# A change to a kernel

A Trainium2 kernel in Tile for eight cores. Each change is traced through the code before it is run; then its result is given, and at the end why.

## The inputs

From the reference program:

~~~python
D_MODEL = 1024
BATCH = 1
SEQ = 256
DEPTH = 2
CTX_LEN = 256
GRID_W = 64
Q_BLOCK = 128
ROPE_BASE = 10000.0
NORM_EPS = 1e-6
MLA_HEADS = 8
MLA_NOPE = 64
MLA_ROPE = 32
MLA_V = 64
Q_LORA = 256
KV_LORA = 128
MLA_WIDTH = MLA_HEADS * MLA_V
CONV_CH = 512
CONV_WIDTH = 31
DIFF_HEADS = 4
DIFF_HD = 64
DIFF_WIDTH = DIFF_HEADS * 2 * DIFF_HD
N_BRANCH = 3
IN_SPLITS = (Q_LORA, KV_LORA, MLA_ROPE, 2 * CONV_CH, DIFF_WIDTH, DIFF_WIDTH, DIFF_WIDTH, N_BRANCH * D_MODEL)
IN_COLS = Q_LORA + KV_LORA + MLA_ROPE + 2 * CONV_CH + 3 * DIFF_WIDTH + N_BRANCH * D_MODEL
N_GROUPS = 4
EXPERTS_PER_GROUP = 8
N_EXPERTS = N_GROUPS * EXPERTS_PER_GROUP
TOP_K_IN_GROUP = 2
EXPERT_FF = 256
kernel_name = 'hybrid_mla_conformer_diffattn_hmoe_block'
~~~

The reference program's inputs, by name, type and shape, before any split over the cores:

~~~text
x: bfloat16 [1, 256, 1024]
c: bfloat16 [1, 1024]
ctx: bfloat16 [1, 256, 1024]
c_ctx: bfloat16 [1024]
w_ada: bfloat16 [2, 1024, 6144]
b_ada: bfloat16 [2, 6144]
norm1_g: bfloat16 [2, 1024]
w_in: bfloat16 [2, 1024, 6048]
q_norm_g: bfloat16 [2, 256]
w_uq: bfloat16 [2, 256, 768]
kv_norm_g: bfloat16 [2, 128]
w_ukv: bfloat16 [2, 128, 1024]
conv_w: bfloat16 [2, 31, 512]
conv_b: bfloat16 [2, 512]
conv_ln_g: bfloat16 [2, 512]
conv_ln_b: bfloat16 [2, 512]
lam_q1: bfloat16 [2, 64]
lam_k1: bfloat16 [2, 64]
lam_q2: bfloat16 [2, 64]
lam_k2: bfloat16 [2, 64]
diff_subln_g: bfloat16 [2, 128]
w_o_mla: bfloat16 [2, 512, 1024]
w_o_conv: bfloat16 [2, 512, 1024]
w_o_diff: bfloat16 [2, 512, 1024]
w_out: bfloat16 [2, 1024, 1024]
norm2_g: bfloat16 [2, 1024]
w_rg: bfloat16 [2, 1024, 4]
b_rg: bfloat16 [2, 4]
w_re: bfloat16 [2, 1024, 32]
b_re: bfloat16 [2, 32]
w_gate: bfloat16 [2, 32, 1024, 256]
w_up: bfloat16 [2, 32, 1024, 256]
w_down: bfloat16 [2, 32, 256, 1024]
final_g: bfloat16 [1024]
~~~

## The kernel

This version passes the check below. Parts that the changes do not touch are left out, as marked.

~~~python
import math
import numpy as np
from concourse import mybir
import concourse.bass as bass
F32 = mybir.dt.float32
BF = mybir.dt.bfloat16
FH = mybir.dt.float16
I32 = mybir.dt.int32
ACT = mybir.ActivationFunctionType
ALU = mybir.AluOpType
AX = mybir.AxisListType
GROUPS = [list(range(8))]
EPS = 1e-6
# ... lines 14 to 26 left out
def _tables():
# ... lines 28 to 37 left out
    sind = np.concatenate([np.sin(d), -np.sin(d)], 0)
    rope_d = np.stack([cosd, sind], 1).astype(np.float32)
    rope_a = np.zeros((48, 2, 256), np.float32)
    rope_a[0:16, 0], rope_a[32:48, 0] = np.cos(a), np.cos(a)
    rope_a[0:16, 1], rope_a[32:48, 1] = np.sin(a), -np.sin(a)
    rope_k = np.zeros((8, 48, 2, 64), np.float32)
# ... lines 44 to 46 left out
    sel = np.zeros((8, 32, 4, 128), np.float16)
# ... lines 48 to 50 left out
    return rope_d, rope_a, rope_k, sel
def kernel(tc, ins, outs):
    nc = tc.nc
# ... lines 54 to 60 stand in the diff
    sel_d = nc.inline_tensor(sel_np)
    from contextlib import ExitStack
    with ExitStack() as st:
# ... lines 64 to 72 stand in the diff
                if n > 1024:
# ... lines 74 to 88 stand in the diff
                cc.wait_inc(cc.sems[0], inc, acquire=[dst])
        def a2a(dst, src, pattern):
# ... lines 91 to 139 stand in the diff
        V.tensor_copy(v64[:], tpp2[:])
        lamp = cst.tile([64, 4], F32, name="lamp")
        V.tensor_tensor(lamp[:, 0:2], v64[:, 48:50], v64[:, 50:52], op=ALU.mult)
        V.tensor_tensor(lamp[:, 2:4], v64[:, 52:54], v64[:, 54:56], op=ALU.mult)
        lps = ps([128, 4])
        T.matmul(lps[:], ones[0:64, :], lamp[:], start=True, stop=True)
        lame = cst.tile([128, 4], F32, name="lame")
        S.activation(lame[:], lps[:], ACT.Exp)
        nlam = cst.tile([128, 2], F32, name="nlam")
        V.tensor_tensor(nlam[:], lame[:, 2:4], lame[:, 0:2], op=ALU.subtract)
# ... lines 150 to 171 stand in the diff
        ropek = cst.tile([48, 2, 64], F32, name="ropek")
        selh = cst.tile([32, 4, 128], FH, name="selh")
        def load_tables():
            SY.dma_start(out=roped, in_=roped_d[:, :, :])
# ... lines 176 to 190 stand in the diff
            aps = ps([128, 6, 4])
            for j in range(6):
                for k in range(8):
                    T.matmul(aps[:, j, :], wada[l][j // 2][:, k, (j % 2) * 128 : (j % 2) * 128 + 128], cs[:, k, :, :], start=(k == 0), stop=(k == 7))
            asb = sm.tile([128, 6, 4], F32, name="asb")
            V.tensor_copy(asb[:], aps[:])
            own = sm.tile([128, 2, 6], F32, name="aown")
            for s in range(2):
                V.tensor_tensor(own[:, s, :], asb[:, :, s], asb[:, :, 2 + s], op=ALU.add)
                o = off["bada"] + l * 6
                V.tensor_tensor(own[:, s, :], own[:, s, :], vec[:, o : o + 6], op=ALU.add)
            allc = one.tile([128, 8, 12], F32, name=f"adag{l}")
            gather(allc[:], own[:].rearrange("p s j -> p (s j)"), "R p f -> S p R f")
            ada = one.tile([128, 2, 48], F32, name=f"ada{l}")
            for s in range(2):
                V.tensor_copy(ada[:, s, :].rearrange("p (r j) -> p r j", r=8), allc[:, :, s * 6 : s * 6 + 6])
            av = ada[:].rearrange("p s (q k) -> p s q k", q=6)
            res = {}
            for nm, q, g in (("1", 1, "n1"), ("2", 4, "n2")):
                sc = one.tile([128, 2, 8], F32, name=f"sc{l}{nm}")
                gv = vec[:, off[g] + 8 * l : off[g] + 8 * l + 8]
                V.scalar_tensor_tensor(sc[:], av[:, :, q, :], 1.0, bc(gv, 1, [128, 2, 8]), op0=ALU.add, op1=ALU.mult)
                res["sc" + nm] = sc[:]
            res["sh1"], res["g1"], res["sh2"], res["g2"] = (av[:, :, q, :] for q in (0, 2, 3, 5))
            return res
        def kst(ap, ns):
            return ap[:, 0:ns, :].rearrange("p s k -> p k s").unsqueeze(3).to_broadcast([128, 8, ns, 32])
        def norm_mod(xt, n, ns, sc, sh, name):
            sq = wk.tile([128, 8, n], F32, name="sq")
            S.activation(sq[:], xt, ACT.Square)
# ... lines 221 to 227 stand in the diff
            V.tensor_tensor(hv, hv, kst(sc, ns), op=ALU.mult)
            V.tensor_tensor(hv, hv, kst(sh, ns), op=ALU.add)
            return h
        def split(hi, lo, src, eng=None):
            S.copy(hi, src)
            V.tensor_tensor(lo, src, hi, op=ALU.subtract)
        W = [dict(), dict()]
        def load_proj(l):
            w = W[l]
            wi = ins["w_in"][l]
            kp = lambda ap: ap.rearrange("(k p) c -> p k c", p=128)
            w["s"] = wp.tile([128, 8, 416], BF, name="w_s")
            SY.dma_start(out=w["s"][:], in_=kp(wi[:, 0:416]))
            w["kr"] = wp.tile([128, 8, 48], BF, name="w_kr")
            PL.memset(w["kr"][:], 0.0)
            PL.tensor_copy(w["kr"][:, :, 0:16], w["s"][:, :, 384:400])
            PL.tensor_copy(w["kr"][:, :, 32:48], w["s"][:, :, 400:416])
            w["glu"] = wp.tile([128, 8, 128], BF, name="w_glu")
            SY.dma_start(out=w["glu"][:, :, 0:64], in_=kp(wi[:, bass.ds(pid * 64 + C_GLU, 64)]))
            SY.dma_start(out=w["glu"][:, :, 64:128], in_=kp(wi[:, bass.ds(pid * 64 + (C_GLU + 512), 64)]))
            w["qk"] = wp.tile([128, 8, 128], BF, name="w_qk")
            SY.dma_start(out=w["qk"][:, :, 0:64], in_=kp(wi[:, bass.ds(pid * 64 + C_DQ, 64)]))
            SY.dma_start(out=w["qk"][:, :, 64:128], in_=kp(wi[:, bass.ds(pid * 64 + C_DK, 64)]))
            w["dv"] = wp.tile([128, 8, 128], BF, name="w_dv")
            SY.dma_start(out=w["dv"][:], in_=kp(wi[:, bass.ds((pid // 2) * 128 + C_DV, 128)]))
            w["uq"] = wp.tile([128, 2, 112], BF, name="w_uq")
            PL.memset(w["uq"][:], 0.0)
            uq = ins["w_uq"][l]
            SY.dma_start(out=w["uq"][:, :, 0:80], in_=kp(uq[:, bass.ds(pid * 96, 80)]))
            SY.dma_start(out=w["uq"][:, :, 96:112], in_=kp(uq[:, bass.ds(pid * 96 + 80, 16)]))
            w["ukv"] = wp.tile([128, 128], BF, name="w_ukv")
            SY.dma_start(out=w["ukv"][:], in_=ins["w_ukv"][l][:, bass.ds(pid * 128, 128)])
            cw = wp.tile([31, 128], BF, name="w_cv")
            for i in range(2):
                SY.dma_start(out=cw[:, i * 64 : (i + 1) * 64], in_=ins["conv_w"][l][:, bass.ds(pid * 64, 64)])
            cps = ps([128, 32], BF)
            T.transpose(cps[:, 0:31], cw[:], identb[0:31, 0:31])
            cwt = wp.tile([128, 31], F32, name="cwt")
            V.tensor_copy(cwt[:], cps[:, 0:31])
            dg = wp.tile([128, 31, 128], BF, name="dg")
            for t in range(31):
                PL.tensor_scalar(dg[:, t, :], identb[:], cwt[:, t : t + 1], None, op0=ALU.mult)
# ... lines 270 to 282 stand in the diff
            w["r"] = wp.tile([128, 8, 36], F32, name="w_rf")
            PL.tensor_copy(w["r"][:], wr[:])
            br = wp.tile([1, 36], BF, name="b_r")
            SY.dma_start(out=br[:, 0:4], in_=ins["b_rg"][l : l + 1, :])
# ... lines 287 to 300 stand in the diff
        for t_ in cown:
            PL.memset(t_[:], 0.0)
        t2k = cst.tile([48, 64], F32, name="t2k")
# ... lines 304 to 310 stand in the diff
            h = norm_mod(xt, 64, 2, ada["sc1"], ada["sh1"], "h")
            hown = wk.tile([128, 2, 8, 64], FH, name="hown")
# ... lines 313 to 318 stand in the diff
                for i in range(16):
                    k, a = i // 2, i % 2
                    lw = w["s"][:, k, c * 128 : c * 128 + 128] if c < 3 else w["kr"][:, k, :]
                    T.matmul(cps[0:m, c, :], lw, hown[:, a, k, :], start=(i == 0), stop=(i == 15))
            csq = wk.tile([128, 3, 64], F32, name="csq")
            S.activation(csq[:], cps[:, 0:3, :], ACT.Square)
            ssp = ps([128, 2, 64])
# ... lines 326 to 335 stand in the diff
                rc = rr[:, 0:64] if c < 2 else rr[:, 64:128]
                V.scalar_tensor_tensor(cn[:, c, :], cps[:, c, :], vec[:, gi : gi + 1], rc, op0=ALU.mult, op1=ALU.mult)
            co = cown[l]
            split(co[:, 0, 0:3, :], co[:, 1, 0:3, :], cn[:, 0:3, :])
# ... lines 340 to 342 left out
            V.tensor_tensor(cn[0:48, 3, :], cn[0:48, 3, :], t2k[:], op=ALU.add)
            split(co[0:48, 0, 3, :], co[0:48, 1, 3, :], cn[0:48, 3, :])
            cG = g8.tile([128, 8, 2, 4, 64], FH, name="cG", tag="g8")
            gather(cG[:].rearrange("p r a k t -> p r (a k t)"), co[:].rearrange("p a k t -> p (a k t)"), "R p f -> S p R f")
            gps = ps([128, 8, 64])
            for i in range(16):
# ... lines 349 to 357 stand in the diff
            if l == 0:
                for s in range(2):
                    src = uu[:, :, 32 * s : 32 * s + 32]
                    hi = up[64 * s : 64 * s + 64, 0, 15:271].rearrange("p (r j) -> p r j", j=32)
                    lo = up[64 * s : 64 * s + 64, 1, 15:271].rearrange("p (r j) -> p r j", j=32)
                    V.tensor_copy(hi, src)
                    hi0 = hi
                    if s == 1:
                        h0 = wk.tile([64, 8, 32], FH, name="uh0")
                        V.tensor_copy(h0[:], src)
                        hi0 = h0[:]
                    V.tensor_tensor(lo, src, hi0, op=ALU.subtract)
            else:
                uhl = wk.tile([64, 2, 256], FH, name="uhl")
                src = uu[:, :, 0:32]
                hi = uhl[:, 0, :].rearrange("p (r j) -> p r j", j=32)
                lo = uhl[:, 1, :].rearrange("p (r j) -> p r j", j=32)
                V.tensor_copy(hi, src)
                V.tensor_tensor(lo, src, hi, op=ALU.subtract)
                V.tensor_copy(up[0:64, :, 15:158], uhl[:, :, 0:143])
                V.tensor_copy(up[64:128, :, 0:143], uhl[:, :, 113:256])
            vps = ps([128, 256])
            for t in range(31):
                for a in range(2):
                    T.matmul(vps[:, 0:nt], w["dg"][:, t, :], up[:, a, t : t + nt], start=(t == 0 and a == 0), stop=(t == 30 and a == 1))
# ... lines 383 to 392 stand in the diff
            for i in range(16):
                k, a = i // 2, i % 2
                T.matmul(qkps[:], w["qk"][:, k, :], hG[:, :, a, k, :], start=(i == 0), stop=(i == 15))
            dq = wk.tile([64, 2, 256], F32, name="dq")
            dk = wk.tile([64, 2, 256], F32, name="dk")
            for dst, b in ((dq, 0), (dk, 64)):
                for s in range(2):
                    if s == 1 and dst is dq and l == 1:
                        continue
                    S.copy(dst[:, s, :].rearrange("p (r j) -> p r j", j=32), qkps[b : b + 64, :, 32 * s : 32 * s + 32])
                t2 = wk.tile([64, 256], F32, name="t2d")
                V.tensor_tensor(t2[32:64, :], dst[0:32, 0, :], roped[0:32, 1, :], op=ALU.mult)
# ... lines 405 to 411 stand in the diff
                T.matmul(dvp[:], w["dv"][:, k, :], hG[:, :, a, k, :], start=(i == 0), stop=(i == 15))
            dvt = wk.tile([128, 2, 256], F32, name="dvt")
            for s in range(2):
                S.copy(dvt[:, s, :].rearrange("p (r j) -> p r j", j=32), dvp[:, :, 32 * s : 32 * s + 32])
# ... lines 416 to 422 stand in the diff
                T.matmul(qps[:], w["uq"][:, c, :], cG[:, :, a, c, :], start=(i == 0), stop=(i == 3))
            kps = ps([128, 8, 64])
            for a in range(2):
                T.matmul(kps[:], w["ukv"][:], cG[:, :, a, 2, :], start=(a == 0), stop=(a == 1))
            aq = wk.tile([112, 2, 256], F32, name="aq")
            ak = wk.tile([112, 2, 256], F32, name="ak")
            for s in range(ns):
                S.copy(aq[:, s, :].rearrange("p (r j) -> p r j", j=32), qps[:, :, 32 * s : 32 * s + 32])
            V.tensor_tensor(t2a[96:112, :], aq[64:80, 0, :], ropea[64:80, 1, :], op=ALU.mult)
            V.tensor_tensor(t2a[64:80, :], aq[96:112, 0, :], ropea[96:112, 1, :], op=ALU.mult)
            V.tensor_tensor(aq[64:112, 0, :], aq[64:112, 0, :], ropea[64:112, 0, :], op=ALU.mult)
            V.tensor_tensor(aq[64:112, 0, :], aq[64:112, 0, :], t2a[64:112, :], op=ALU.add)
            for s in range(2):
                S.copy(ak[0:64, s, :].rearrange("p (r j) -> p r j", j=32), kps[0:64, :, 32 * s : 32 * s + 32])
                V.tensor_tensor(ak[64:112, s, :].rearrange("p (r j) -> p r j", j=32), cG[0:48, :, 0, 3, 32 * s : 32 * s + 32], cG[0:48, :, 1, 3, 32 * s : 32 * s + 32], op=ALU.add)
            avt = wk.tile([128, 2, 256], F32, name="avt")
            for s in range(2):
                V.tensor_copy(avt[64:128, s, :].rearrange("p (r j) -> p r j", j=32), kps[64:128, :, 32 * s : 32 * s + 32])
# ... lines 441 to 495 stand in the diff
            cq2 = wk.tile([64, 8, To], F32, name="cq2")
            S.activation(cq2[:], cu[:], ACT.Square)
            lnp = ps([64, 2, To])
            for r in range(8):
                T.matmul(lnp[:, 0, :], ones[0:64, 0:64], cu[:, r, :], start=(r == 0), stop=(r == 7))
            for r in range(8):
                T.matmul(lnp[:, 1, :], ones[0:64, 0:64], cq2[:, r, :], start=(r == 0), stop=(r == 7))
            mean = sm.tile([64, To], F32, name="mean")
            V.tensor_scalar(mean[:], lnp[:, 0, :], 1.0 / 512, None, op0=ALU.mult)
            m2 = sm.tile([64, To], F32, name="m2")
# ... lines 506 to 530 stand in the diff
            V.scalar_tensor_tensor(dd[:], rv[:, :, 1, :], nlam[:, l : l + 1], rv[:, :, 0, :], op0=ALU.mult, op1=ALU.add)
            d2 = wk.tile([128, 4, To], F32, name="d2")
# ... lines 533 to 539 stand in the diff
            split(ob[:, 0, 8:12, :], ob[:, 1, 8:12, :], dd[:])
            put(rba[:], 4)
            yb = wk.tile([128, 8, To], F32, name="yb")
            for b, gi in ((0, 1), (1, 0), (2, 2)):
                yp = ps([128, 8, To])
                for m in range(8):
                    for i in range(8):
                        c, a = i // 2, i % 2
                        T.matmul(yp[:, m, :], w["o"][2 * b + c // 2][:, c % 2, 128 * m : 128 * m + 128], ob[:, a, 4 * b + c, :], start=(i == 0), stop=(i == 7))
                gv = rbg[:].rearrange("p r c t -> p (r c) t")[:, 8 * gi : 8 * gi + 8, :]
# ... lines 550 to 604 left out
            cbT = wk.tile([32, To], FH, name="cbT")
            V.tensor_copy(cbT[:], cbp[:])
            cbG = wk.tile([32, 8, To], FH, name="cbG")
            gather(cbG[:], cbT[:], "R p f -> S p R f")
            hid = g8.tile([128, 8, 8, To], FH, name="hid", tag="g8")
            for e in range(4):
                bp = ps([128, 8, To])
                T.matmul(bp[:], selh[:, e, :], cbG[:], start=True, stop=True)
                bcs = wk.tile([128, 8, To], F32, name="bcs")
                S.copy(bcs[:], bp[:])
                for f in range(2):
                    ap_ = ps([128, 8, To])
                    for k in range(8):
                        T.matmul(ap_[:], w["g"][e][:, k, 128 * f : 128 * f + 128], h2G[:, :, k, :], start=(k == 0), stop=(k == 7))
                    up_ = ps([128, 8, To])
# ... lines 620 to 626 stand in the diff
            rby = one.tile([128, 8, 8, To], FH, name="rby", tag="g16")
            for m in range(8):
                yp = ps([128, 8, To])
                for i in range(8):
                    T.matmul(yp[:], w["d"][i // 2][:, i % 2, 128 * m : 128 * m + 128], hid[:, i], start=(i == 0), stop=(i == 7))
                (V.tensor_copy if m % 2 else S.copy)(sby[:, :, m, :], yp[:])
            a2a(rby[:].rearrange("p r m t -> p r (m t)"), sby[:].rearrange("p r m t -> p r (m t)"), "R p S f -> S p R f")
            zp = ps([128, 8, To])
            for r in range(8):
                T.matmul(zp[:], identh[:], rby[:, r], start=(r == 0), stop=(r == 7))
            z = wk.tile([128, 8, To], F32, name="z")
            zv = z[:].rearrange("p k (s j) -> p k s j", s=ns)
            V.scalar_tensor_tensor(z[:], zp[:], 1.0 / HS, x1[:], op0=ALU.mult, op1=ALU.bypass) if False else V.tensor_scalar(z[:], zp[:], 1.0 / HS, None, op0=ALU.mult)
            V.tensor_tensor(zv, zv, kst(ada["g2"], ns), op=ALU.mult)
# ... lines 641 to 664 stand in the diff
        fo = wk.tile([32, 1024], BF, name="fo")
        for i in range(2):
            fp = ps([32, 4, 128])
            for k in range(4):
                T.transpose(fp[:, k, :], fh[:, 4 * i + k, :], ident[:])
            V.tensor_copy(fo[:, 512 * i : 512 * i + 512], fp[:].rearrange("p k d -> p (k d)"))
        fG = one.tile([32, 8, 1024], BF, name="fG", tag="g16")
        gather(fG[:], fo[:], "R p f -> S p R f")
        SY.dma_start(out=outs[0][0].rearrange("(r p) d -> p r d", p=32), in_=fG[:])
~~~

## The check

Each version is built for the chip and then run in the instruction-level simulator with its race detector on. The run must end, and the outputs must be finite and agree with the reference within bounds. A version can fail by a data race, a semaphore race, a deadlock, NaN or inf, wrong values, a read of memory that it has not written, or a refusal by the build. The simulator fills memory that was never written with NaN and refuses most reads of bytes that still belong to an earlier tile. Tile gives a tile its slot at its first write; tiles of one tag take their slots in the order in which the code first writes them, while other ready work may be reordered; a deadlock over slots is found when the kernel is built. The race detector takes semaphore waits and drains, with what follows from them, as order. Queue order serves between TensorE's matmuls and transposes, except in the row-tile case below; on another engine it does not order a compute instruction's write after an earlier compute instruction's read, whatever the distance. It also counts as data races, when nothing orders them, two engines on one PSUM bank and 32-partition quadrant, reads included; two matmuls from different row tiles of one tiling mode into one bank and quadrant; and two Pool instructions in which different Q7 cores both read or both write the same 16 partitions, the cores being counted from each operand's start partition. A wait on an engine's compute instruction covers its earlier compute instructions. Most reads of SBUF or PSUM bytes last written under another tensor's name are refused, padding included.

## Change 1, to the kernel above

~~~diff
--- before.py
+++ after.py
@@ -54,7 +54,8 @@
     V, S, T, PL, SY = nc.vector, nc.scalar, nc.tensor, nc.gpsimd, nc.sync
     pid = nc.sync.partition_id()
     rope_d_np, rope_a_np, rope_k_np, sel_np = _tables()
-    ident_d = nc.inline_tensor(np.eye(128, dtype=np.float32))
+    import ml_dtypes
+    identb_d = nc.inline_tensor(np.eye(128).astype(ml_dtypes.bfloat16))
     roped_d = nc.inline_tensor(rope_d_np)
     ropea_d = nc.inline_tensor(rope_a_np)
     ropek_d = nc.inline_tensor(rope_k_np)
@@ -64,9 +65,10 @@
         cst = st.enter_context(tc.sbuf_pool(name="cst", bufs=1))
         wp = st.enter_context(tc.sbuf_pool(name="wp", bufs=1))
         wsp = st.enter_context(tc.sbuf_pool(name="wsp", bufs=13))
-        fp_ = st.enter_context(tc.sbuf_pool(name="fp", bufs=15))
+        fp_ = st.enter_context(tc.sbuf_pool(name="fp", bufs=11))
         hp_ = st.enter_context(tc.sbuf_pool(name="hp", bufs=7))
         g8 = st.enter_context(tc.sbuf_pool(name="g8", bufs=2))
+        atp = st.enter_context(tc.sbuf_pool(name="atp", bufs=2))
         class _WK:
             def tile(self, shape, dt, name):
                 n = int(np.prod(shape[1:])) * (4 if dt == F32 else 2)
@@ -74,15 +76,25 @@
                     return fp_.tile(shape, dt, name=name, tag="f")
                 return hp_.tile(shape, dt, name=name, tag="h")
         wk = _WK()
-        def stream(shape, src):
+        def stream(shape, src, dep=None):
             t = wsp.tile(shape, BF, name="wst", tag="ws")
+            gate(t, dep)
             SY.dma_start(out=t[:], in_=src)
             return t
         one = st.enter_context(tc.sbuf_pool(name="one", bufs=1))
         sm = st.enter_context(tc.sbuf_pool(name="sm", bufs=3))
-        psp = st.enter_context(tc.psum_pool(name="psp", bufs=8))
+        psp = st.enter_context(tc.psum_pool(name="psp", bufs=4))
+        psa = st.enter_context(tc.psum_pool(name="psa", bufs=2))
         def ps(shape, dt=F32, name="ps"):
             return psp.tile(shape, dt, name=name, tag="b")
+        S.preload_act_table_set("natural_log_exp_and_others")
+        def gate(t, dep):
+            if dep is not None:
+                PL.tensor_copy(t[0:1, 0, 0:1], dep)
+        def silu_of(out, e, x):
+            V.tensor_scalar(e, e, 1.0, None, op0=ALU.add)
+            V.reciprocal(e, e)
+            V.tensor_tensor(out, x, e, op=ALU.mult)
         def gather(dst, src, pattern):
             with tc.collective(replica_groups=GROUPS, shared_outs=[dst], sems=1) as cc:
                 inc = cc.remote_dma_broadcast_einops(dst, src, remote_sem=cc.sems[0], repeat=pattern)
@@ -91,49 +103,68 @@
             with tc.collective(replica_groups=GROUPS, shared_outs=[dst], sems=1) as cc:
                 inc = cc.remote_dma_broadcast_einops(dst, src, remote_sem=cc.sems[0], rearrange=pattern)
                 cc.wait_inc(cc.sems[0], inc, acquire=[dst])
+        xrow = wk.tile([64, 1024], BF, name="xrow")
+        rows = cst.tile([128, 128], BF, name="rows")
+        rowb = cst.tile([128, 128], BF, name="rowb")
+        rows64 = cst.tile([64, 64], BF, name="rows64")
+        identb = cst.tile([128, 128], BF, name="identb")
         ident = cst.tile([128, 128], F32, name="ident")
-        SY.dma_start(out=ident[:], in_=ident_d[:, :])
-        rows = cst.tile([128, 128], BF, name="rows")
         V.memset(rows[:], 0.0)
+        V.memset(rowb[:], 0.0)
+        V.memset(rows64[:], 0.0)
         off = {}
-        nrow = 0
-        def addrows(key, ap, n):
-            nonlocal nrow
-            off[key] = nrow
-            S.dma_start(out=rows[nrow : nrow + n, :], in_=ap)
-            nrow += n
-        addrows("c", ins["c"].rearrange("o (k p) -> (o k) p", p=128), 8)
-        addrows("cc", ins["c_ctx"].rearrange("(k p) -> k p", p=128), 8)
-        addrows("bada", ins["b_ada"].rearrange("l (k p) -> (l k) p", p=128), 12)
-        addrows("n1", ins["norm1_g"].rearrange("l (k p) -> (l k) p", p=128), 16)
-        addrows("qn", ins["q_norm_g"].rearrange("l (k p) -> (l k) p", p=128), 4)
-        addrows("kvn", ins["kv_norm_g"][:, :], 2)
-        addrows("n2", ins["norm2_g"].rearrange("l (k p) -> (l k) p", p=128), 16)
-        addrows("fin", ins["final_g"].rearrange("(k p) -> k p", p=128), 8)
-        addrows("sub", ins["diff_subln_g"][:, :], 2)
-        rows64 = cst.tile([64, 64], BF, name="rows64")
-        V.memset(rows64[:], 0.0)
-        for i, k in enumerate(("conv_b", "conv_ln_g", "conv_ln_b")):
-            S.dma_start(out=rows64[i * 16 : (i + 1) * 16, :], in_=ins[k].rearrange("l (k p) -> (l k) p", p=64))
-        for i, k in enumerate(("lam_q1", "lam_k1", "lam_q2", "lam_k2")):
-            S.dma_start(out=rows64[48 + 2 * i : 50 + 2 * i, :], in_=ins[k][:, :])
-        xrow = wk.tile([64, 1024], BF, name="xrow")
+        def addrows(eng, tile, key, ap, at, n, base=0):
+            off[key] = base + at
+            eng.dma_start(out=tile[at : at + n, :], in_=ap)
+        addrows(SY, rows, "c", ins["c"].rearrange("o (k p) -> (o k) p", p=128), 0, 8)
+        addrows(S, rows, "cc", ins["c_ctx"].rearrange("(k p) -> k p", p=128), 8, 8)
+        SY.dma_start(out=identb[:], in_=identb_d[:, :])
+        addrows(S, rows, "bada", ins["b_ada"].rearrange("l (k p) -> (l k) p", p=128), 16, 12)
+        addrows(S, rows, "n1", ins["norm1_g"].rearrange("l (k p) -> (l k) p", p=128), 28, 16)
+        wada = {}
+        def load_ada(l, dep=None):
+            wada[l] = [stream([128, 8, 256], ins["w_ada"][l][:, 256 * i : 256 * i + 256].rearrange("(k p) c -> p k c", p=128), dep) for i in range(3)]
+        load_ada(0)
         SY.dma_start(out=xrow[0:32, :], in_=ins["x"][0])
         SY.dma_start(out=xrow[32:64, :], in_=ins["ctx"][0])
-        wada = {}
-        def load_ada(l):
-            wada[l] = [stream([128, 8, 256], ins["w_ada"][l][:, 256 * i : 256 * i + 256].rearrange("(k p) c -> p k c", p=128)) for i in range(3)]
-        load_ada(0)
+        addrows(PL, rowb, "qn", ins["q_norm_g"].rearrange("l (k p) -> (l k) p", p=128), 0, 4, 128)
+        addrows(PL, rowb, "kvn", ins["kv_norm_g"][:, :], 4, 2, 128)
+        addrows(PL, rowb, "n2", ins["norm2_g"].rearrange("l (k p) -> (l k) p", p=128), 6, 16, 128)
+        addrows(PL, rowb, "fin", ins["final_g"].rearrange("(k p) -> k p", p=128), 22, 8, 128)
+        addrows(PL, rowb, "sub", ins["diff_subln_g"][:, :], 30, 2, 128)
+        for i, k in enumerate(("conv_b", "conv_ln_g", "conv_ln_b")):
+            PL.dma_start(out=rows64[i * 16 : (i + 1) * 16, :], in_=ins[k].rearrange("l (k p) -> (l k) p", p=64))
+        for i, k in enumerate(("lam_q1", "lam_k1", "lam_q2", "lam_k2")):
+            PL.dma_start(out=rows64[48 + 2 * i : 50 + 2 * i, :], in_=ins[k][:, :])
         identh = cst.tile([128, 128], FH, name="identh")
-        V.tensor_copy(identh[:], ident[:])
-        identb = cst.tile([128, 128], BF, name="identb")
-        V.tensor_copy(identb[:], ident[:])
+        V.tensor_copy(identh[:], identb[:])
+        V.tensor_copy(ident[:], identb[:])
         ones = cst.tile([128, 128], F32, name="ones")
         V.memset(ones[:], 1.0)
+        eps = cst.tile([128, 1], F32, name="eps")
+        V.memset(eps[:], EPS)
+        vec = cst.tile([128, 256], F32, name="vec")
         tpp = ps([128, 128], BF)
         T.transpose(tpp[:], rows[:], identb[:])
-        vec = cst.tile([128, 128], F32, name="vec")
-        V.tensor_copy(vec[:], tpp[:])
+        V.tensor_copy(vec[:, 0:128], tpp[:])
+        cc_in = vec[:, off["c"] : off["c"] + 16]
+        cth = cst.tile([128, 16], F32, name="cth")
+        S.activation(cth[:], cc_in, ACT.Exp, scale=-1.0)
+        silu_of(cth[:], cth[:], cc_in)
+        cs = cst.tile([128, 8, 2, 2], FH, name="cs")
+        chi = cs[:, :, 0, :].rearrange("p k s -> p s k")
+        clo = cs[:, :, 1, :].rearrange("p k s -> p s k")
+        cv = cth[:].rearrange("p (s k) -> p s k", s=2)
+        V.tensor_copy(chi, cv)
+        V.tensor_tensor(clo, cv, chi, op=ALU.subtract)
+        xps = ps([128, 8, 64], BF)
+        for k in range(8):
+            T.transpose(xps[:, k, :], xrow[:, k * 128 : (k + 1) * 128], identb[0:64, 0:64])
+        xT = cst.tile([128, 8, 64], F32, name="xT")
+        V.tensor_copy(xT[:], xps[:])
+        tppb = ps([128, 128], BF)
+        T.transpose(tppb[:], rowb[:], identb[:])
+        V.tensor_copy(vec[:, 128:256], tppb[:])
         tpp2 = ps([64, 64], BF)
         T.transpose(tpp2[:], rows64[:], identb[0:64, 0:64])
         v64 = cst.tile([64, 64], F32, name="v64")
@@ -150,22 +181,6 @@
         lam_init = [0.8 - 0.6 * math.exp(-0.3 * l) for l in range(2)]
         for l in range(2):
             V.tensor_scalar(nlam[:, l : l + 1], nlam[:, l : l + 1], -lam_init[l], None, op0=ALU.add)
-        xps = ps([128, 8, 64], BF)
-        for k in range(8):
-            T.transpose(xps[:, k, :], xrow[:, k * 128 : (k + 1) * 128], identb[0:64, 0:64])
-        xT = cst.tile([128, 8, 64], F32, name="xT")
-        V.tensor_copy(xT[:], xps[:])
-        cc_in = vec[:, off["c"] : off["c"] + 16]
-        cth = cst.tile([128, 16], F32, name="cth")
-        S.activation(cth[:], cc_in, ACT.Tanh, scale=0.5)
-        V.scalar_tensor_tensor(cth[:], cth[:], 1.0, cc_in, op0=ALU.add, op1=ALU.mult)
-        V.tensor_scalar(cth[:], cth[:], 0.5, None, op0=ALU.mult)
-        cs = cst.tile([128, 8, 2, 2], FH, name="cs")
-        chi = cs[:, :, 0, :].rearrange("p k s -> p s k")
-        clo = cs[:, :, 1, :].rearrange("p k s -> p s k")
-        cv = cth[:].rearrange("p (s k) -> p s k", s=2)
-        V.tensor_copy(chi, cv)
-        V.tensor_tensor(clo, cv, chi, op=ALU.subtract)
         ropet = cst.tile([112, 2, 256], F32, name="ropet")
         roped = ropet[0:64]
         ropea = ropet
@@ -176,15 +191,10 @@
             SY.dma_start(out=ropea[64:112], in_=ropea_d[:, :, :])
             SY.dma_start(out=ropek[:], in_=ropek_d[bass.ds(pid, 1)].rearrange("o p a t -> (o p) a t"))
             SY.dma_start(out=selh[:], in_=sel_d[bass.ds(pid, 1)].rearrange("o p a t -> (o p) a t"))
-        def rsqrt(ss, P, n, cols):
-            v = sm.tile([P, cols], F32, name="rv")
-            V.tensor_scalar(v[:], ss, 1.0 / n, EPS, op0=ALU.mult, op1=ALU.add)
-            return newton(v, P, cols)
-        def newton(v, P, cols):
-            y = sm.tile([P, cols], F32, name="ry")
-            S.activation(y[:], v[:], ACT.Ln)
-            S.activation(y[:], y[:], ACT.Exp, scale=-0.5)
-            return y
+        def rsqrt(out, ss, n):
+            P = ss.shape[0]
+            S.activation(out, ss, ACT.Ln, scale=1.0 / n, bias=eps[0:P])
+            S.activation(out, out, ACT.Exp, scale=-0.5)
         def bc(ap, axis, shape):
             return ap.unsqueeze(axis).to_broadcast(shape)
         def ada_layer(l):
@@ -221,7 +231,8 @@
             sps = ps([128, n])
             for k in range(8):
                 T.matmul(sps[:], ones[:], sq[:, k, :], start=(k == 0), stop=(k == 7))
-            r = rsqrt(sps[:], 128, 1024, n)
+            r = sm.tile([128, n], F32, name="rn")
+            rsqrt(r[:], sps[:], 1024)
             h = wk.tile([128, 8, n], F32, name="h")
             V.tensor_tensor(h[:], xt, bc(r[:], 1, [128, 8, n]), op=ALU.mult)
             hv = h[:].rearrange("p k (s j) -> p k s j", s=ns)
@@ -270,13 +281,13 @@
             w["dg"] = dg
             w["gt"] = wp.tile([128, 8, 384], BF, name="w_gt")
             SY.dma_start(out=w["gt"][:], in_=kp(wi[:, bass.ds(pid * 384 + C_G, 384)]))
-        def load_tail(l):
+        def load_tail(l, dep=None):
             w = W[l]
             w["o"] = []
             for k in ("w_o_conv", "w_o_mla", "w_o_diff"):
                 for i in range(2):
-                    w["o"].append(stream([128, 2, 1024], ins[k][l][256 * i : 256 * i + 256].rearrange("(k p) c -> p k c", p=128)))
-            w["out"] = [stream([128, 2, 1024], ins["w_out"][l][256 * i : 256 * i + 256].rearrange("(k p) c -> p k c", p=128)) for i in range(4)]
+                    w["o"].append(stream([128, 2, 1024], ins[k][l][256 * i : 256 * i + 256].rearrange("(k p) c -> p k c", p=128), dep))
+            w["out"] = [stream([128, 2, 1024], ins["w_out"][l][256 * i : 256 * i + 256].rearrange("(k p) c -> p k c", p=128), dep) for i in range(4)]
             wr = wp.tile([128, 8, 36], BF, name="w_r")
             SY.dma_start(out=wr[:, :, 0:4], in_=ins["w_rg"][l].rearrange("(k p) c -> p k c", p=128))
             SY.dma_start(out=wr[:, :, 4:36], in_=ins["w_re"][l].rearrange("(k p) c -> p k c", p=128))
@@ -287,14 +298,14 @@
             SY.dma_start(out=br[:, 4:36], in_=ins["b_re"][l : l + 1, :])
             w["br"] = wp.tile([1, 36], F32, name="b_rf")
             PL.tensor_copy(w["br"][:], br[:])
-        def load_moe(l):
+        def load_moe(l, dep=None):
             w = W[l]
             w["g"], w["u"], w["d"] = [], [], []
             for e in range(4):
-                w["g"].append(stream([128, 8, 256], ins["w_gate"][l, e].rearrange("(k p) c -> p k c", p=128)))
-                w["u"].append(stream([128, 8, 256], ins["w_up"][l, e].rearrange("(k p) c -> p k c", p=128)))
+                w["g"].append(stream([128, 8, 256], ins["w_gate"][l, e].rearrange("(k p) c -> p k c", p=128), dep))
+                w["u"].append(stream([128, 8, 256], ins["w_up"][l, e].rearrange("(k p) c -> p k c", p=128), dep))
             for e in range(4):
-                w["d"].append(stream([128, 2, 1024], ins["w_down"][l, e].rearrange("(k p) c -> p k c", p=128)))
+                w["d"].append(stream([128, 2, 1024], ins["w_down"][l, e].rearrange("(k p) c -> p k c", p=128), dep))
         krown = cst.tile([128, 2, 4, 64], FH, name="cown0")
         krown1 = cst.tile([128, 2, 4, 64], FH, name="cown1")
         cown = [krown, krown1]
@@ -304,7 +315,7 @@
         V.memset(t2k[:], 0.0)
         t2a = cst.tile([112, 256], F32, name="t2a")
         V.memset(t2a[:], 0.0)
-        def layer(l, xt, ada):
+        def layer(l, xt, ada, after_h, hook):
             ns = 2 if l == 0 else 1
             To = 32 * ns
             w = W[l]
@@ -313,6 +324,7 @@
             split(hown[:, 0], hown[:, 1], h[:])
             hG = one.tile([128, 8, 2, 8, 64], FH, name="hG", tag="g16")
             gather(hG[:].rearrange("p r a k t -> p r (a k t)"), hown[:].rearrange("p a k t -> p (a k t)"), "R p f -> S p R f")
+            after_h(hG[0:1, 0, 0, 0, 0:1])
             cps = ps([128, 4, 64])
             for c in range(4):
                 m = 128 if c < 3 else 48
@@ -326,10 +338,9 @@
             T.matmul(ssp[:, 0, :], ones[:], csq[:, 0, :], start=True, stop=False)
             T.matmul(ssp[:, 0, :], ones[:], csq[:, 1, :], start=False, stop=True)
             T.matmul(ssp[:, 1, :], ones[:], csq[:, 2, :], start=True, stop=True)
-            vv = sm.tile([128, 128], F32, name="rv2")
-            V.tensor_scalar(vv[:, 0:64], ssp[:, 0, :], 1.0 / 256, EPS, op0=ALU.mult, op1=ALU.add)
-            V.tensor_scalar(vv[:, 64:128], ssp[:, 1, :], 1.0 / 128, EPS, op0=ALU.mult, op1=ALU.add)
-            rr = newton(vv, 128, 128)
+            rr = sm.tile([128, 128], F32, name="rr")
+            rsqrt(rr[:, 0:64], ssp[:, 0, :], 256)
+            rsqrt(rr[:, 64:128], ssp[:, 1, :], 128)
             cn = wk.tile([128, 4, 64], F32, name="cn")
             for c in range(3):
                 gi = off["qn"] + 2 * l + c if c < 2 else off["kvn"] + l
@@ -349,9 +360,9 @@
                 k, a = i // 2, i % 2
                 T.matmul(gps[:], w["glu"][:, k, :], hG[:, :, a, k, :], start=(i == 0), stop=(i == 15))
             sg = wk.tile([64, 8, 64], F32, name="sg")
-            S.activation(sg[:], gps[64:128], ACT.Tanh, scale=0.5)
+            S.activation(sg[:], gps[64:128], ACT.Exp, scale=-1.0)
             uu = wk.tile([64, 8, 64], F32, name="uu")
-            V.scalar_tensor_tensor(uu[:], sg[:], 1.0, gps[0:64], op0=ALU.add, op1=ALU.mult)
+            silu_of(uu[:], sg[:], gps[0:64])
             up = one.tile([128, 2, 286], FH, name="upad")
             V.memset(up[:], 0.0)
             nt = 256 if l == 0 else 128
@@ -383,10 +394,10 @@
             sbc = one.tile([64, 8, To], F32, name="sbc")
             if l == 0:
                 for s in range(2):
-                    S.activation(sbc[:, :, 32 * s : 32 * s + 32], vps[64 * s : 64 * s + 64, :].rearrange("p (r j) -> p r j", j=32), ACT.Copy, scale=0.5)
+                    S.activation(sbc[:, :, 32 * s : 32 * s + 32], vps[64 * s : 64 * s + 64, :].rearrange("p (r j) -> p r j", j=32), ACT.Copy)
             else:
                 for s in range(2):
-                    S.activation(sbc[:, 4 * s : 4 * s + 4, :], vps[64 * s : 64 * s + 64, 0:128].rearrange("p (r j) -> p r j", j=32), ACT.Copy, scale=0.5)
+                    S.activation(sbc[:, 4 * s : 4 * s + 4, :], vps[64 * s : 64 * s + 64, 0:128].rearrange("p (r j) -> p r j", j=32), ACT.Copy)
             rbc = one.tile([64, 8, To], F32, name="rbc")
             a2a(rbc[:], sbc[:], "R p S f -> S p R f")
             qkps = ps([128, 8, 64])
@@ -405,7 +416,7 @@
                 V.tensor_tensor(t2[0:32, :], dst[32:64, 0, :], roped[32:64, 1, :], op=ALU.mult)
                 V.tensor_tensor(dst[:, 0, :], dst[:, 0, :], roped[:, 0, :], op=ALU.mult)
                 V.tensor_tensor(dst[:, 0, :], dst[:, 0, :], t2[:], op=ALU.add)
-            dv = wk.tile([128, 4, 2, 128], FH, name="dv")
+            dv = wk.tile([128, 4, 128], F32, name="dv")
             dvp = ps([128, 8, 64])
             for i in range(16):
                 k, a = i // 2, i % 2
@@ -416,7 +427,7 @@
             dvps = ps([128, 4, 128])
             for kt in range(4):
                 T.transpose(dvps[:, kt, :], dvt[:].rearrange("p s t -> p (s t)")[:, 128 * kt : 128 * kt + 128], ident[:])
-            split(dv[:, :, 0, :], dv[:, :, 1, :], dvps[:])
+            V.tensor_copy(dv[:], dvps[:])
             qps = ps([112, 8, 64])
             for i in range(4):
                 c, a = i // 2, i % 2
@@ -441,55 +452,72 @@
             avps = ps([128, 4, 64])
             for kt in range(4):
                 T.transpose(avps[:, kt, :], avt[64:128].rearrange("p s t -> p (s t)")[:, 128 * kt : 128 * kt + 128], ident[64:128, 64:128])
-            av = wk.tile([128, 4, 2, 64], FH, name="av")
-            split(av[:, :, 0, :], av[:, :, 1, :], avps[:])
-            def attend(q, k, v, d, scale, s, dst):
-                for i in range(2):
-                    k0 = 0 if s == 0 else 256
-                    nk = 512 - k0
-                    kts = list(range(k0 // 128, 4))
-                    sp = ps([128, 512])
-                    T.matmul(sp[:, 0:nk], q[:, s, 128 * i : 128 * i + 128], k[:].rearrange("p s t -> p (s t)")[:, k0:512], start=True, stop=True)
-                    mx = sm.tile([128, 1], F32, name="mx")
-                    V.tensor_reduce(mx[:], sp[:, 0:nk], axis=AX.X, op=ALU.max)
-                    V.tensor_scalar(mx[:], mx[:], -scale, None, op0=ALU.mult)
-                    pr = wk.tile([128, 512], FH, name="pr")
-                    rs = sm.tile([128, 1], F32, name="rs")
-                    S.activation(pr[:, 0:nk], sp[:, 0:nk], ACT.Exp, bias=mx[:], scale=scale, accum_out=rs[:])
-                    V.reciprocal(rs[:], rs[:])
-                    dgm = wk.tile([128, 128], FH, name="dgm")
-                    V.tensor_scalar(dgm[:], identh[:], rs[:], None, op0=ALU.mult)
-                    tp = ps([128, 4, 128])
-                    for n, kt in enumerate(kts):
-                        T.matmul(tp[:, n, :], pr[:, 128 * n : 128 * n + 128], dgm[:], start=True, stop=True)
-                    pt = wk.tile([128, 4, 128], FH, name="pt")
-                    nn = len(kts)
-                    S.copy(pt[:, 0:nn, :], tp[:, 0:nn, :])
-                    op = ps([d, 128])
-                    for n, kt in enumerate(kts):
-                        for a in range(2):
-                            T.matmul(op[:], v[:, kt, a, :], pt[:, n, :], start=(n == 0 and a == 0), stop=(n == nn - 1 and a == 1))
-                    V.tensor_copy(dst[:, 4 * i : 4 * i + 4, 32 * s : 32 * s + 32], op[:].rearrange("p (r j) -> p r j", j=32))
+            av = wk.tile([128, 4, 64], F32, name="av")
+            V.tensor_copy(av[:], avps[:])
+            def scores(q, k, scale, s, i):
+                k0 = 0 if s == 0 else 256
+                nk = 512 - k0
+                sp = psa.tile([128, 512], F32, name="sp", tag="sp")
+                T.matmul(sp[:, 0:nk], q[:, s, 128 * i : 128 * i + 128], k[:].rearrange("p s t -> p (s t)")[:, k0:512], start=True, stop=True)
+                mx = sm.tile([128, 1], F32, name="mx")
+                V.tensor_reduce(mx[:], sp[:, 0:nk], axis=AX.X, op=ALU.max)
+                V.tensor_scalar(mx[:], mx[:], -scale, None, op0=ALU.mult)
+                pr = atp.tile([128, 512], F32, name="pr")
+                rs = sm.tile([128, 1], F32, name="rs")
+                S.activation(pr[:, 0:nk], sp[:, 0:nk], ACT.Exp, bias=mx[:], scale=scale, accum_out=rs[:])
+                V.reciprocal(rs[:], rs[:])
+                dgm = atp.tile([128, 128], F32, name="dgm")
+                V.tensor_scalar(dgm[:], ident[:], rs[:], None, op0=ALU.mult)
+                return pr, dgm
+            def mix(pr, dgm, v, d, s, i, dst):
+                kts = list(range(0 if s == 0 else 2, 4))
+                nn = len(kts)
+                tp = psa.tile([128, 4, 128], F32, name="tp", tag="tp")
+                for n in range(nn):
+                    T.matmul(tp[:, n, :], pr[:, 128 * n : 128 * n + 128], dgm[:], start=True, stop=True)
+                pt = atp.tile([128, 4, 128], F32, name="pt")
+                (S.copy if i else V.tensor_copy)(pt[:, 0:nn, :], tp[:, 0:nn, :])
+                op = ps([d, 128])
+                for n, kt in enumerate(kts):
+                    T.matmul(op[:], v[:, kt, :], pt[:, n, :], start=(n == 0), stop=(n == nn - 1))
+                V.tensor_copy(dst[:, 4 * i : 4 * i + 4, 32 * s : 32 * s + 32], op[:].rearrange("p (r j) -> p r j", j=32))
             sbd = one.tile([128, 8, To], F32, name="sbd")
             sba = one.tile([64, 8, To], F32, name="sba")
             rbd = one.tile([128, 8, To], F32, name="rbd")
             rba = one.tile([64, 8, To], F32, name="rba")
+            jobs = []
             for s in range(ns):
-                attend(dq, dk, dv, 128, 0.125, s, sbd)
-            a2a(rbd[:], sbd[:], "R p S f -> S p R f")
+                for i in range(2):
+                    jobs.append((dq, dk, dv, 128, 0.125, s, i, sbd))
             for s in range(ns):
-                attend(aq, ak, av, 64, 1.0 / math.sqrt(96), s, sba)
-            a2a(rba[:], sba[:], "R p S f -> S p R f")
-            sbg = one.tile([128, 8, 3, To], FH, name="sbg")
-            rbg = one.tile([128, 8, 3, To], FH, name="rbg")
+                for i in range(2):
+                    jobs.append((aq, ak, av, 64, 1.0 / math.sqrt(96), s, i, sba))
+            pend = []
+            def flush():
+                (q, k, v, d, scale, s, i, dst), pr, dgm = pend.pop(0)
+                mix(pr, dgm, v, d, s, i, dst)
+                if s == ns - 1 and i == 1:
+                    a2a(rbd[:] if d == 128 else rba[:], dst[:], "R p S f -> S p R f")
+            for jb in jobs:
+                q, k, v, d, scale, s, i, dst = jb
+                pr, dgm = scores(q, k, scale, s, i)
+                pend.append((jb, pr, dgm))
+                if len(pend) > 1:
+                    flush()
+            flush()
+            sbg = one.tile([128, 8, 3, To], F32, name="sbg")
+            rbg = one.tile([128, 8, 3, To], F32, name="rbg")
             for c in range(3):
                 gp = ps([128, 8, To])
-                for k in range(8):
-                    T.matmul(gp[:], w["gt"][:, k, 128 * c : 128 * c + 128], hG[:, :, 0, k, 0:To], start=(k == 0), stop=(k == 7))
-                gt = wk.tile([128, 8, To], F32, name="gt")
-                S.activation(gt[:], gp[:], ACT.Tanh, scale=0.5)
-                V.tensor_scalar(sbg[:, :, c, :], gt[:], 0.5, 0.5, op0=ALU.mult, op1=ALU.add)
+                np_ = 2 if l == 0 else 1
+                for i in range(8 * np_):
+                    k, a = i // np_, i % np_
+                    T.matmul(gp[:], w["gt"][:, k, 128 * c : 128 * c + 128], hG[:, :, a, k, 0:To], start=(i == 0), stop=(i == 8 * np_ - 1))
+                S.activation(sbg[:, :, c, :], gp[:], ACT.Exp, scale=-1.0)
+                V.tensor_scalar(sbg[:, :, c, :], sbg[:, :, c, :], 1.0, None, op0=ALU.add)
+                V.reciprocal(sbg[:, :, c, :], sbg[:, :, c, :])
             a2a(rbg[:].rearrange("p r c t -> p r (c t)"), sbg[:].rearrange("p r c t -> p r (c t)"), "R p S f -> S p R f")
+            hook()
             bcv = lambda i: v64[:, 16 * i + 8 * l : 16 * i + 8 * l + 8].unsqueeze(2).to_broadcast([64, 8, To])
             cu = wk.tile([64, 8, To], F32, name="cu")
             V.tensor_tensor(cu[:], rbc[:], bcv(0), op=ALU.add)
@@ -506,25 +534,25 @@
             V.tensor_tensor(m2[:], mean[:], mean[:], op=ALU.mult)
             var = sm.tile([64, To], F32, name="var")
             V.scalar_tensor_tensor(var[:], lnp[:, 1, :], 1.0 / 512, m2[:], op0=ALU.mult, op1=ALU.subtract)
-            V.tensor_scalar(var[:], var[:], 0.0, EPS, op0=ALU.max, op1=ALU.add)
-            rl = newton(var, 64, To)
+            V.tensor_scalar(var[:], var[:], 0.0, None, op0=ALU.max)
+            rl = sm.tile([64, To], F32, name="rl")
+            rsqrt(rl[:], var[:], 1)
             V.tensor_tensor(cu[:], cu[:], bc(mean[:], 1, [64, 8, To]), op=ALU.subtract)
             V.tensor_tensor(cu[:], cu[:], bc(rl[:], 1, [64, 8, To]), op=ALU.mult)
             V.tensor_tensor(cu[:], cu[:], bcv(1), op=ALU.mult)
             V.tensor_tensor(cu[:], cu[:], bcv(2), op=ALU.add)
             ct = wk.tile([64, 8, To], F32, name="ct")
-            S.activation(ct[:], cu[:], ACT.Tanh, scale=0.5)
-            V.scalar_tensor_tensor(ct[:], ct[:], 1.0, cu[:], op0=ALU.add, op1=ALU.mult)
-            V.tensor_scalar(ct[:], ct[:], 0.5, None, op0=ALU.mult)
+            S.activation(ct[:], cu[:], ACT.Exp, scale=-1.0)
+            silu_of(ct[:], ct[:], cu[:])
             ob = one.tile([128, 2, 12, To], FH, name="ob")
             def put(src, c0):
                 hi0 = wk.tile([64, 8, To], FH, name="phi")
-                lo0 = wk.tile([64, 8, To], FH, name="plo")
-                split(hi0[:], lo0[:], src)
-                for a, t in ((0, hi0), (1, lo0)):
-                    tv = t[:].rearrange("p (c b) t -> p c b t", b=2)
-                    for b in range(2):
-                        V.tensor_copy(ob[64 * b : 64 * b + 64, a, c0 : c0 + 4, :], tv[:, :, b, :])
+                V.tensor_copy(hi0[:], src)
+                for b in range(2):
+                    sv = src.rearrange("p (c b) t -> p c b t", b=2)[:, :, b, :]
+                    hv = hi0[:].rearrange("p (c b) t -> p c b t", b=2)[:, :, b, :]
+                    S.copy(ob[64 * b : 64 * b + 64, 0, c0 : c0 + 4, :], sv)
+                    V.tensor_tensor(ob[64 * b : 64 * b + 64, 1, c0 : c0 + 4, :], sv, hv, op=ALU.subtract)
             put(ct[:], 0)
             dd = wk.tile([128, 4, To], F32, name="dd")
             rv = rbd[:].rearrange("p (h m) t -> p h m t", m=2)
@@ -533,7 +561,8 @@
             S.activation(d2[:], dd[:], ACT.Square)
             dps = ps([128, 4 * To])
             T.matmul(dps[:], ones[:], d2[:].rearrange("p h t -> p (h t)"), start=True, stop=True)
-            rd = rsqrt(dps[:], 128, 128, 4 * To)
+            rd = wk.tile([128, 4 * To], F32, name="rd")
+            rsqrt(rd[:], dps[:], 128)
             sg_ = sm.tile([128, 1], F32, name="subg")
             V.tensor_scalar(sg_[:], vec[:, off["sub"] + l : off["sub"] + l + 1], 1.0 - lam_init[l], None, op0=ALU.mult)
             V.scalar_tensor_tensor(dd[:], dd[:], sg_[:], rd[:].rearrange("p (h t) -> p h t", h=4), op0=ALU.mult, op1=ALU.mult)
@@ -620,7 +649,8 @@
                     for k in range(8):
                         T.matmul(up_[:], w["u"][e][:, k, 128 * f : 128 * f + 128], h2G[:, :, k, :], start=(k == 0), stop=(k == 7))
                     sl = wk.tile([128, 8, To], F32, name="sl")
-                    S.activation(sl[:], ap_[:], ACT.Silu)
+                    S.activation(sl[:], ap_[:], ACT.Exp, scale=-1.0)
+                    silu_of(sl[:], sl[:], ap_[:])
                     V.tensor_tensor(sl[:], sl[:], up_[:], op=ALU.mult)
                     V.tensor_tensor(hid[:, 2 * e + f], sl[:], bcs[:], op=ALU.mult)
             sby = g8.tile([128, 8, 8, To], FH, name="sby", tag="g8")
@@ -641,24 +671,29 @@
             x2 = one.tile([128, 8, To], F32, name=f"x2_{l}")
             V.tensor_tensor(x2[:], z[:], x1[:], op=ALU.add)
             return x2
+        ada0 = ada_layer(0)
+        load_proj(0)
         load_tables()
-        load_proj(0)
-        ada0 = ada_layer(0)
-        load_tail(0)
-        load_moe(0)
-        load_ada(1)
-        x2 = layer(0, xT[:], ada0)
+        def after_h0(dep):
+            load_tail(0, dep)
+            load_moe(0, dep)
+            load_ada(1, dep)
+        ada1 = []
+        def hook0():
+            load_proj(1)
+        x2 = layer(0, xT[:], ada0, after_h0, hook0)
         ada1 = ada_layer(1)
-        load_proj(1)
-        load_tail(1)
-        load_moe(1)
-        x4 = layer(1, x2[:], ada1)
+        def after_h1(dep):
+            load_tail(1, dep)
+            load_moe(1, dep)
+        x4 = layer(1, x2[:], ada1, after_h1, lambda: None)
         sq = wk.tile([128, 8, 32], F32, name="sq")
         S.activation(sq[:], x4[:], ACT.Square)
         sps = ps([128, 32])
         for k in range(8):
             T.matmul(sps[:], ones[:], sq[:, k, :], start=(k == 0), stop=(k == 7))
-        r = rsqrt(sps[:], 128, 1024, 32)
+        r = sm.tile([128, 32], F32, name="rn")
+        rsqrt(r[:], sps[:], 1024)
         fh = wk.tile([128, 8, 32], F32, name="fh")
         V.tensor_tensor(fh[:], x4[:], bc(r[:], 1, [128, 8, 32]), op=ALU.mult)
         V.tensor_tensor(fh[:], fh[:], vec[:, off["fin"] : off["fin"] + 8].unsqueeze(2).to_broadcast([128, 8, 32]), op=ALU.mult)
~~~

### Trace

1. The hunks, in order.
 - Constants: `identb_d` (bf16) replaces `ident_d`.
 - Pools: `fp` 15 to 11, new `atp` (2), `psp` 8 to 4, new `psa` (2).
 - `stream` takes `dep`; `gate`, `silu_of` and a table preload are added.
 - Prologue: `rows` is split into `rows` and `rowb`, `vec` widens to 256 columns, and the xT and silu(c) work moves up.
 - `rsqrt` becomes Ln with scale and bias, then Exp, without `newton`.
 - `load_tail`, `load_moe` and `load_ada` take a gate that reads `hG`.
 - Sigmoids become Exp, add 1, reciprocal.
 - Attention is split into `scores` and `mix`, in fp32, one job ahead.
 - Gates: `sbg`/`rbg` become fp32, with the hi and lo halves in layer 0.
 - `put` is rewritten, SiLU in the experts goes through Exp, and the driver order changes with `hook0`.

2. PSUM banks. `psp` has one tag "b" with 4 slots. `psa` has tags "sp" and "tp" with 2 each; `[128, 512]` fp32 is 2048 bytes, one bank. The total is 4 + 2 + 2 = 8 banks. Does anything printed need five "b" tiles at once? An expert holds `bp`, `ap_`, `up_`: three. The cq/ckv part holds `cps` and `ssp`, with `gps` possibly ahead: three. `qps`, `kps`, `avps` also make three. No printed stretch needs a fifth.

3. Vector rows. `rows` takes 0-7, 8-15, 16-27 and 28-43. `rowb` takes 0-3, 4-5, 6-21, 22-29 and 30-31 with base 128, so `off["qn"]` = 128, `off["kvn"]` = 132, `off["n2"]` = 134, `off["fin"]` = 150, `off["sub"]` = 158. `V.tensor_copy(vec[:, 128:256], tppb[:])` fills those columns. Rows never loaded are zero from `V.memset(rowb[:], 0.0)`. `cc_in` is columns 0-15, both `c` and `cc`. `ident` and `identh` are copied from `identb`, which the SY DMA writes. Every column has a writer before its read.

4. `rsqrt`. `S.activation(out, ss, ACT.Ln, scale=1.0 / n, bias=eps[0:P])` gives ln(ss/n + EPS), and Exp with -0.5 gives the inverse root. The Trainium skill gives ACTIVATE as func(scale*in + bias), with a per-partition bias operand allowed. `eps` is memset to EPS on 128 partitions. For `var`, `n` is 1 and the clamp at 0 stays, so the argument is at least 1e-6. The values are equivalent to before.

5. Sigmoids. For GLU, old: (tanh(g/2)+1)*u, halved later by `scale=0.5`. New: u/(1+exp(-g)), with the plain Copy. The factor agrees. For `ct` and `cth` the old 0.5 is gone with the tanh. In `silu_of(sl[:], sl[:], ap_[:])` one input is in PSUM and one in SBUF, which VectorE may take. In `silu_of(uu[:], sg[:], gps[0:64])` both inputs start at partition 0. Overflow would need an argument below about -88; normalised activations do not suggest that.

6. Attention. Jobs for layer 0: dq (s0,i0), (s0,i1), (s1,i0), (s1,i1), then four aq jobs. Trip 1: `scores` takes pr slot 0 and `pend` has 1 entry, so no flush. Trip 2: pr slot 1, `pend` is 2, `mix` of job 1 runs and releases slot 0. Trip 5 (first aq): `mix` of job 4 has s = 1 = ns-1 and i = 1, so `a2a(rbd)` is issued after all four writes of `sbd`. The last `flush()` sends `sba`. Layer 1 has 2 + 2 jobs and the same pattern. Two `pr`/`dgm` slots suffice.
 For s = 1, `kts` = [2, 3], `pr` columns 0-255 are read, and those are the `nk` = 256 written. `pt[:, 0:nn, :]` is written before its read. In `tp`, each start=True matmul is complete in itself, so clearing the bank's bits loses nothing. `v[:, kt, :]`, `pt`, `pr` and `dgm` are all fp32, consistently.

7. `put`. `S.copy(ob[64*b...], sv)` moves partitions 0-63 to 64-127 for b = 1. The subtraction has both SBUF inputs at partition 0, so the Trainium skill's different-quadrant hang does not arise. `ob` rows 0-7 keep all writers. `hi0` holds the same fp16 rounding as the hi half.

8. Pool "f" with 11 slots. Slots above 1024 bytes: xrow, sq, h, hown, sg, uu, dq, dk, dvt, dv, aq, ak, avt, cu, cq2, ct and later ones. At attention five are held (dq, dk, dv, aq, ak). The others are released by work already in the code before them. Printed lines never hold 11 at once. The "h" tiles (dd, d2, rd, phi, av among them) stay under 7.

9. Gate legality. `PL.tensor_copy(t[0:1, 0, 0:1], dep)` is SBUF to SBUF, fp16 to bf16, shape [1,1], from `hG[0:1, 0, 0, 0, 0:1]`, written by the collective. Every gate starts at partition 0, one Q7 core. The DMA afterwards overwrites the element; Tile tracks that dependency.

10. Weight slots: can the gates close a cycle? `wsp` has 13. Tiles 1-3 are ada0, 4-9 `o`, 10-13 `out`, 14-25 moe, 26-28 ada1. Tile 14 needs ada0's release. Tile 25 needs 12 releases. Tile 26 needs 13, all of ada0, `o` and `out`. Tiles 27 and 28 need the 14th and 15th, so `g[0]` and `u[0]` must be released by expert 0. These gates read `hG`, so `hG`, tag g16 with one slot, stays held until then. `rby` (g16) is first written after the expert loop, so expert 0 does not depend on it. The cycle is open for the printed tiles.

11. `h2G` is created in the omitted lines 550-604. Were it in g16, it would wait for `hG`'s release, which waits for gates 27 and 28, which wait for matmuls reading `h2G`. Its tag is not visible. In g8 the chain cG, h2G, hid, sby works with two slots, so this is no shown fault, only a risk.

12. Layer 1: tail 29-38, moe 39-50. Tile 50 needs 37 releases, tiles 1-37, nine of the ten tail tiles, all used before the experts. No cycle.

13. `hook0` calls `load_proj(1)` after the last `w["gt"]` matmul of layer 0; the single-slot `wp` tiles that `load_proj` rewrites have had all their layer 0 readers in the code by then. `w = W[l]` binds layer 0's dict, so later uses of `w["o"]` and `w["g"]` are unaffected.

14. SBUF space. `fp` -8192, `atp` +2*(2048+512+2048) = +9216, `sbg`/`rbg` +6144, `cst` near +800, `sm` near -4600: about +3.4 KiB net. Visible pools come to roughly 205 KiB against about 208, but the omitted tiles prevent a full sum. Not decided against the kernel.

15. Weighing. No printed line yields a race, wrong value or unwritten read. The riskiest new access is the Pool read of `hG` by the gates of ada1, closed for visible tiles by `rby` being written only after the expert loop. The remaining risk is a slot deadlock through `h2G`'s hidden tag, then space. The forecast is a pass, with moderate confidence.

Verdict before the run: it passes the check (chance of passing: 57 in 100).

### Result

The version passed the check.

## Why change 1 passed

A near version produced NaN or inf:

~~~text
concourse.bass_interp.WorkerFailure: Worker process crashed during simulation: 1 (exit code 1), 2 (exit code 1), 3 (exit code 1), 4 (exit code 1), 5 (exit code 1), 6 (exit code 1), 7 (exit code 1), 8 (exit code 1)
Worker 1 raised bass_rust.NonfiniteError: ps_201 has 512 nan elements, 12.5%
(The other workers' errors are in this exception's `raised`, and on stderr.)
~~~

From that version to this one:

~~~diff
--- before.py
+++ after.py
@@ -112,4 +112,5 @@
         V.memset(rows[:], 0.0)
         V.memset(rowb[:], 0.0)
+        V.memset(rows64[:], 0.0)
         off = {}
         def addrows(eng, tile, key, ap, at, n, base=0):
~~~

The change rewrites the vector loading, and `rows64` is, like `rows` and `rowb`, a tile that is only partly loaded. The first loop fills rows 0 to 47 (3 × 16), the lambda loop rows 48 to 55 (4 × 2). Rows 56 to 63 have no DMA, yet `T.transpose(tpp2[:], rows64[:], identb[0:64, 0:64])` reads all 64. What makes those eight rows defined is `V.memset(rows64[:], 0.0)`, which the change keeps but moves up beside the memsets of `rows` and `rowb`; it stood ahead of the loads of `rows64` before as well.

The near version lacks exactly that line. Memory never written is NaN in the simulator, and rows 56 to 63 become columns 56 to 63 of the transpose: 8 × 64 = 512 elements of 4096, the 12.5% in the message. That transpose is the only printed reader of `rows64`, so `ps_201` is `tpp2`. `rows` and `rowb` have their own memsets in both versions.

The deciding rule comes from the check and the message: a NaN in a written tile that is then copied stops the run, even where no printed line uses the value beyond copying it to `v64`. The lambda products read columns 48 to 55 of `v64`, and `bcv` reads columns 0 to 47. What a chip would give in those columns was not run.

The trace in hindsight. The forecast was right. No single step decided it. Step 3 closed the unloaded rows of `rowb` by its memset, but never counted `rows64`, whose rows 56 to 63 depend on the line that the near version lacks; step 15 instead named the gate reads as the riskiest access. Step 14 is false in "about +3.4 KiB net": its own terms, -8192 + 9216 + 6144 + 800 - 4600, give 3368 bytes, about 3.3 KiB. The pass settles the doubts of steps 11 and 14: neither a slot deadlock through `h2G` nor lack of space occurs. Those steps rested on left-out lines, and step 8's claim that 11 slots suffice was partly unproved as well. Its list holds for layer 0 only: in layer 1 `To` is 32, so `cu`, `cq2` and `ct` are 1024 bytes each, fail `n > 1024` and take "h" slots, which its count of "h" tiles leaves out.

To carry over. When loads into a shared staging tile are rearranged, count the rows each DMA fills against the rows a full-tile transpose reads, for every such tile, and find the memset that covers the remainder, even if the resulting columns are unused.
